# A change to a kernel

A Trainium2 kernel in raw Bass. Each change is traced through the code before it is run; then its result is given, and at the end why.

## The inputs

From the reference program:

~~~python
D_MODEL = 1024
BATCH = 1
SEQ = 256
DEPTH = 2
MIX_WIDTH = D_MODEL
GDN_HEADS = 4
GDN_HEAD_DIM = 128
GDN_WIDTH = GDN_HEADS * GDN_HEAD_DIM
GDN_CONV = 4
GDN_CHUNK = 64
NSA_HEADS = 8
NSA_KV_HEADS = 2
NSA_HEAD_DIM = 64
NSA_WIDTH = NSA_HEADS * NSA_HEAD_DIM
NSA_KV_WIDTH = NSA_KV_HEADS * NSA_HEAD_DIM
CMP_LEN = 32
CMP_STRIDE = 16
CMP_HIDDEN = 2 * NSA_HEAD_DIM
SEL_BLOCK = 64
N_SELECT = 16
WINDOW = 512
Q_BLOCK = 128
ROPE_THETA = 500000.0
ROT_DIM = NSA_HEAD_DIM // 4
D_FF = 2816
N_ADA = 9
NORM_EPS = 1e-6
IN_SIZES = (3 * GDN_WIDTH, GDN_WIDTH, GDN_HEADS, GDN_HEADS,
            NSA_WIDTH, NSA_KV_WIDTH, NSA_KV_WIDTH, NSA_KV_WIDTH,
            NSA_KV_WIDTH, NSA_KV_WIDTH, NSA_KV_WIDTH, 3 * NSA_HEADS)
IN_WIDTH = sum(IN_SIZES)
DEPTH_2 = 1
MLA_HEADS = 8
QK_NOPE = 64
QK_ROPE = 32
V_DIM = 64
Q_LORA = 384
KV_LORA = 256
ROPE_BASE = 10000.0
MLA_OUT = MLA_HEADS * V_DIM
RWKV_HEADS = 8
RWKV_HEAD = 64
RWKV_DIM = RWKV_HEADS * RWKV_HEAD
DECAY_LORA = 64
N_DIR = 2
def setup_inputs(seed=0):
    out = dict(first_inputs(seed))
    for name, value in second_inputs(seed + 1).items():
        if name != "x":
            out[name + "_2"] = value
    return out
def setup_inputs(seed=0):
    import zlib
    import numpy as np
    out = dict(_drawn_inputs(seed))
    spreads = {}
    factors = {'gdn_norm_g': 4.202,
     'cmp_pe_k': 4.237,
     'nsa_norm_g': 3.153,
     'norm_mix_g_2': 3.089,
     'q_norm_g_2': 8.0,
     'kv_norm_g_2': 4.82,
     'k_k_2': 25.93,
     'k_a_2': 2.877,
     'lnx_g_2': 43.56,
     'lnx_b_2': 58.6,
     'gate_b_2': 24.249,
     'router_expert_b_2': 51.6,
     'norm_final_g_2': 7.913,
     'norm_ffn_g_2': 8.0,
     'router_group_b_2': 8.0}
    for name, (base, spread) in spreads.items():
        noise = np.random.default_rng([zlib.crc32(name.encode()), seed]).standard_normal(out[name].shape)
        drawn = base * np.exp(spread * noise) if base else spread * noise
        out[name] = __import__('jax').numpy.asarray(drawn.astype(out[name].dtype))
    for name, factor in factors.items():
        out[name] = (out[name] * factor).astype(out[name].dtype)
    return out
~~~

## The kernel

This version passes the check below. Parts that the changes do not touch are left out, as marked.

~~~python
from contextlib import ExitStack
import numpy as np
import concourse.bass as bass
from concourse import mybir
F32 = mybir.dt.float32
I32 = mybir.dt.int32
ALU = mybir.AluOpType
ACT = mybir.ActivationFunctionType
AX_X = mybir.AxisListType.X
P = 128
D = 1024
KT = D // P
# ... lines 13 to 67 left out
def ada_before(call):
    return sum(n for _, _, n in ADA_CALLS[1:call])
# ... lines 70 to 74 left out
AFTER_FFN, AFTER_BACK = (1, 3, 4, 6), (2, 5, 8)
FOLDED = (1, 2, 3, 4, 5)
# ... lines 77 to 80 left out
    earlier = [m for m in NORMS_TO_H if m < n]
    if n in NORMS_SHIFTED and k in by_act:
        return "h_tile_act", len(by_act) * len(earlier) + by_act.index(k) + 1
    before = sum(len(BY_DVE) if m in NORMS_SHIFTED else KT for m in earlier)
# ... lines 85 to 100 left out
for _name, _n in (
    ("ident", P), ("ones", P), ("mean_d", P), ("inv_freq", 1), ("eps", 1), ("lnx_eps", 1), ("half_pi", 1), ("one", 1),
# ... lines 103 to 112 left out
def constants():
# ... lines 114 to 116 left out
    t["ident"] = (i == j)
# ... lines 118 to 254 left out
def build(nc, weights, experts_up, experts_down, params, consts, x_t, pos, out):
# ... lines 256 to 284 left out
    ps = ctx.enter_context(nc.psum_tensor("ps", [P, 8, 512], F32))
# ... lines 286 to 302 left out
    ident, ones, block_ones = const("ident"), const("ones"), const("block_ones")
# ... lines 304 to 402 left out
    def ada_front_pe(pe):
# ... lines 404 to 415 left out
        for m in range(4):
            mm = pe.matmul(bank(4, 4, 4)[:, m], mod_rows[:, m * P:(m + 1) * P], ident[:, 0:P:32], start=True, stop=True)
# ... lines 418 to 423 left out
    def ada_sums_pe(pe, call):
        pe.wait_ge(S("ada_used"), ada_before(call + 1))
        for r, groups, b, _ in ada_rounds(call):
# ... lines 427 to 430 left out
    def ada_turn_pe(pe, call):
        pe.wait_ge(S("mod_rows"), call + 1)
        for r, groups, _, rows in ada_rounds(call):
            n = 32 * groups
            for m in range(4):
                mm = pe.matmul(bank(7, 16, 4)[:, 4 * r + m, 0:groups], rows[0:n, m * P:(m + 1) * P], ident[0:n, 0:n:32],
# ... lines 437 to 463 left out
    def mod_dve(dve, call):
# ... lines 465 to 473 left out
        else:
            dve.wait_ge(S("ada_sums"), call + 1)
            for r, groups, _, _ in ada_rounds(call):
                part = slice(at + 16 * r, at + 16 * r + 4 * groups)
                by_group = lambda v: v.rearrange("p (g m) -> p g m", m=4)
                own_dve(dve.tensor_tensor(by_group(mod[:, part]), bank(7, 16, 4)[:, 4 * r:4 * r + 4, 0:groups].rearrange("p m g -> p g m"),
                                          by_group(bias[:, 16 * r:16 * r + 4 * groups]), ALU.add))
        for i in range(3):
            if at <= (3 * i + 1) * KT < at + width:
                scale = mod[:, (3 * i + 1) * KT:(3 * i + 2) * KT]
                gain = param("norm_g", (3 * l + i) * KT, KT)
                last = dve.scalar_tensor_tensor(mod_a[:, i, :], scale, 1.0, gain, ALU.add, ALU.mult)
            if at <= (3 * i + 2) * KT < at + width:
                gate = mod[:, (3 * i + 2) * KT:(3 * i + 3) * KT]
                last = dve.tensor_scalar(mod_g[:, i, :], gate, 1.0 if i == 1 else 0.5, None, ALU.mult)
        last.then_inc(S("mod_ready"), 1)
        dve.wait_ge(S("mod_ready"), call + 1)
    def squares(n):
        return h if n == 8 else sq
    def norm_bank(n):
        return 6
    def first_squares_act(act, n):
        for b in range(3):
            act.wait_ge(S("x_ready"), 4 * (n - 1) + b + 1)
            act.activation(sq[:, 2 * b:2 * b + 2, :], xt[:, 2 * b:2 * b + 2, :], ACT.Square).then_inc(S("sq_ready"), 1)
    def fold_squares_dve(dve, n, part):
        own_dve = own(dve, "dve_step")
        dve.wait_ge(S("sq_ready"), 5 * n + 2 + part)
        own_dve(dve.tensor_tensor(sq[:, 0:2], sq[:, 0:2], sq[:, 2 + 2 * part:4 + 2 * part], ALU.add))
        if part == 1:
            dve.tensor_tensor(sq[:, 0], sq[:, 0], sq[:, 1], ALU.add).then_inc(S("sq_folded"), 1)
    def norm_act(act, n, shift=None, call=None):
        if n in AFTER_BACK:
            act.activation(std[:, 2:3], eps_c, ACT.Sqrt)
        for b in range(3 if n in FOLDED and n in AFTER_FFN else 0, 5):
            tiles = slice(2 * b, 2 * b + 2) if b < 3 else slice(b + 3, b + 4)
            if n == 0:
                act.wait_ge(S("x_loaded"), 16)
            elif b != 3 or n not in AFTER_BACK + AFTER_FFN:
                act.wait_ge(S("x_ready"), 4 * (n - 1) + min(b + 1, 4))
            elif n in AFTER_FFN:
                act.wait_ge(S("x_half"), AFTER_FFN.index(n) + 1)
            else:
                act.wait_ge(S("back_added"), 4 * AFTER_BACK.index(n) + 4)
            act.activation(squares(n)[:, tiles, :], xt[:, tiles, :], ACT.Square).then_inc(S("sq_ready"), 1)
        act.wait_ge(S("ms_ready"), n + 1)
        act.activation(std[:, 0:TT], ps[:, norm_bank(n), 0:TT], ACT.Sqrt, bias=eps_c).then_inc(S("std_ready"), 1)
        if n == 0:
            rope_act(act)
        if shift is None:
            return
        act.wait_ge(S("mod_ready"), call + 1)
        by_act = [k for k in range(KT) if k not in BY_DVE]
        for k in by_act:
            act.wait_ge(S("h_scaled"), len(by_act) * NORMS_SHIFTED.index(n) + by_act.index(k) + 1)
            act.activation(h[:, k], h[:, k], ACT.Identity, bias=shift[:, k:k + 1]).then_inc(S("h_tile_act"), 1)
    pair_cols = rstd[:, 128:144].rearrange("p (k m) -> p k m", m=2)
    pair_gain, eps_squared = rstd[:, 144:152], rstd[:, 152:153]
    def pair_gains_dve(dve):
        own_dve = own(dve, "dve_step")
        dve.memset(eps_squared, EPS ** 2)
        dve.tensor_tensor(pair_gain, param("final_g"), param("norm_mix_g"), ALU.mult)
        dve.tensor_scalar(pair_cols[:, :, 0], param("final_g"), 0.0, 1.0 / D, ALU.mult, ALU.add)
        own_dve(dve.tensor_tensor(pair_cols[:, :, 1], param("final_g"), param("final_g"), ALU.mult))
        dve.tensor_scalar(pair_cols[:, :, 1], pair_cols[:, :, 1], EPS, 1.0 / D, ALU.add, ALU.mult).then_inc(S("pair_gains"), 1)
    def norm_pair_act(act):
        for b in range(5):
            tiles = slice(2 * b, 2 * b + 2) if b < 3 else slice(b + 3, b + 4)
            if b != 3:
                act.wait_ge(S("x_ready"), 4 * 5 + min(b + 1, 4))
            else:
                act.wait_ge(S("x_half"), AFTER_FFN.index(6) + 1)
            act.activation(sq[:, tiles, :], xt[:, tiles, :], ACT.Square).then_inc(S("sq_ready"), 1 if b < 4 else 6)
        act.wait_ge(S("ms_ready"), 8)
        act.activation(std[:, TT:2 * TT], bank(6, 256, TT)[:, 0:TT, 1], ACT.Sqrt, bias=eps_squared).then_inc(S("std_ready"), 1)
        act.activation(std[:, 0:TT], bank(6, 256, TT)[:, 0:TT, 0], ACT.Sqrt, bias=eps_c).then_inc(S("std_ready"), 1)
    def norm_pair_pe(pe):
        pe.wait_ge(S("pair_gains"), 1)
        for k in range(KT):
            if k % 2 == 0 or k == KT - 1:
                pe.wait_ge(S("sq_ready"), 5 * 6 + (k // 2 + 1 if k < KT - 1 else 5))
            for t in range(TT):
# ... lines 556 to 567 stand in the diff
        dve.wait_ge(S("root_spread"), 7)
        for k in range(KT):
            dve.scalar_tensor_tensor(h[:, k], xt[:, k], pair_gain[:, k:k + 1], ps[:, 5, 0:T], ALU.mult, ALU.mult).then_inc(S("h_tile_dve"), 1)
        dve.wait_ge(S("root_spread"), 8)
        wait_h(dve, 7)
        for k in range(KT):
# ... lines 574 to 594 stand in the diff
        root = ps[:, norm_bank(n), T:2 * T]
        dve.reciprocal(rstd[:, 0:TT], std[:, 0:TT]).then_inc(S("root_ready"), 1)
        if ada_call is not None:
            mod_dve(dve, ada_call)
        dve.wait_ge(S("root_spread"), n + 1 - (n > 8))
        for k in range(KT):
            to = (h if into is None else into)[:, k]
            if n in BEFORE_FFN and k in BY_DVE:
                to = bank(7, 2, T)[:, BY_DVE.index(k)]
            ins = dve.scalar_tensor_tensor(to, xt[:, k], gain[:, k:k + 1], root, ALU.mult, ALU.mult)
            if into is not None:
                if k % 2 == 1:
                    ins.then_inc(S("x_ready"), 1)
            elif shift is None:
                ins.then_inc(S("h_tile_dve"), 1)
            elif k in BY_DVE:
                own_dve(ins)
                dve.tensor_scalar(h[:, k], to, shift[:, k:k + 1], None, ALU.add).then_inc(S("h_tile_dve"), 1)
            else:
                ins.then_inc(S("h_scaled"), 1)
    def wait_h(eng, n, k=None):
        for t in (range(KT) if k is None else (k,)):
            name, count = h_tile_of(n, t)
            eng.wait_ge(S(name), count)
    def place(at, *dims):
        n = int(np.prod(dims))
        v = arena[:, at:at + n]
        names = "abcd"[:len(dims)]
        if len(dims) == 1:
            return v
        return v.rearrange(f"p ({' '.join(names)}) -> p {' '.join(names)}", **dict(zip(names[1:], dims[1:])))
    hid_all, hid_sums = place(9216, FT, T), place(14848, 4, FT // 2, P)
    up_sums = [place(20480 + 2048 * n, 4, KT // 2, P) for n in range(2)]
    down_sums = [place(20480 + 1024 * n, 4, 2, P) for n in range(4)]
    h_sums = sq.rearrange("p k n -> p (k n)").rearrange("p (s k n) -> p s k n", s=4, n=P)
    seven = [v.rearrange("p a (b n) -> p (a b) n", n=P) for v in (hidden, hid_raw)]
    seven_u = cst[:, N_CONSTS:N_CONSTS + T].rearrange("p (a n) -> p a n", n=P)
    FFN_UNITS = FT // 2
    FFN_LAST = tuple((d + 1) * FFN_UNITS - 1 for d in range(KT // 2))
    COMBINED = FT + KT // 2
    def ffn_order(j, d=None):
        p = (j if d is None else d) % 2
        x, y = bank(2 * p, 4, P), bank(2 * p + 1, 4, P)
        return x, y, bank(4, 4, P) if d == KT // 2 - 1 else y
    def ffn_pool(pool, first, call, norm):
        if norm:
            pool.wait_ge(S("x_ready"), 4 * norm)
        def four(to, a11, a12, a21, a22, n):
            pool.tensor_tensor(to[:, 0], a21, a22, ALU.add).then_inc(S("sum_one"), 1)
            pool.tensor_tensor(to[:, 2], a11, a21, ALU.subtract)
            pool.wait_ge(S("sum_one"), 44 * call + n + 1)
            pool.tensor_tensor(to[:, 1], to[:, 0], a11, ALU.subtract).then_inc(S("sum_two"), 1)
            pool.wait_ge(S("sum_two"), 44 * call + n + 1)
            pool.tensor_tensor(to[:, 3], a12, to[:, 1], ALU.subtract).then_inc(S("sums_ready"), 1)
        half = KT // 2
        for j in range(FT):
            g, v = first + 2 * j, first + 2 * j + 1
            if j >= 2:
                pool.wait_ge(S("chunk_used"), first + 2 * (j - 1))
            wait_chunk(pool, g)
            wait_chunk(pool, v)
            four(up_sums[j % 2], chunk(g)[:, 0:half], chunk(g)[:, half:], chunk(v)[:, 0:half], chunk(v)[:, half:], j)
        for c in range(FT):
            i = first + 2 * FT + c
            pool.wait_ge(S("chunk_used"), first + 2 * FT + (2 * (c // 2) - 2 if c < 4 else c - 3))
            wait_chunk(pool, i)
            w = chunk(i)
            four(down_sums[c % 4], w[:, 0:2], w[:, 2:4], w[:, 4:6], w[:, 6:8], FT + c)
    def ffn_pe(pe, first, call, norm):
        half = KT // 2
        def up(j, which):
            g, v, sums = chunk(first + 2 * j), chunk(first + 2 * j + 1), up_sums[j % 2]
            x, y, z = ffn_order(j)
            into, weight, moving = {
                1: (x[:, 0], g[:, 0:half], h[:, 0:half, 0:P]), 2: (x[:, 1], g[:, half:], h[:, half:, 0:P]),
                3: (z[:, 2], sums[:, 3], h[:, half:, P:T]), 4: (z[:, 3], v[:, half:], h_sums[:, 3]),
                5: (y[:, 0], sums[:, 0], h_sums[:, 0]), 6: (x[:, 2], sums[:, 1], h_sums[:, 2]),
                7: (y[:, 1], sums[:, 2], h_sums[:, 1])}[which]
            for k in range(half):
                if j == 0 and which in (1, 2):
# ... lines 675 to 757 left out
    def ffn_act(act, first, call, base, norm):
# ... lines 759 to 782 left out
        for d in range(KT // 2):
            if d == KT // 2 - 1 and norm + 1 in FOLDED:
# ... lines 785 to 793 left out
    def ffn_dve(dve, first, call, base, norm, gate_col):
# ... lines 795 to 869 left out
        for d in (2, 3):
            if d == 3 and norm + 1 in FOLDED:
# ... lines 872 to 920 left out
    def inv_p1_pe(pe, call, direction, level):
        v = inv_bufs(call)
        base, _ = inv_base(call)
# ... lines 924 to 940 left out
    def inv_xp_pe(pe, call, direction, level, b):
        v = inv_bufs(call)
        _, base_xx = inv_base(call)
# ... lines 944 to 1070 left out
    def layer_pe(pe, l):
# ... lines 1072 to 1134 left out
        def cmp_turn():
            by_dve("nsa", "cmp_p")
            for n in range(4):
                mm = pe.transpose(bank(6, 4, P)[:, n], cmp_p[:, 4 * n:4 * n + 4, :].rearrange("p r c -> p (r c)"), ident)
# ... lines 1139 to 1150 left out
        def turn(n, g):
# ... lines 1152 to 1157 left out
            for i in range(len(heads)):
                for t in range(qt + 1):
                    mm = pe.transpose(bank(6, 4, P)[:, t * len(heads) + i], at_p[:, g, i * nk + t * P:i * nk + (t + 1) * P], ident)
# ... lines 1161 to 1189 left out
        def at_spread():
            by_dve("nsa", "rn")
            for r in range(4):
                for t in range(TT):
                    for g in range(2):
                        at = 8 * t + 2 * r + g
                        mm = pe.matmul(bank(4 + r // 2, 2, T)[64 * g:64 * g + 64, r % 2, t * P:(t + 1) * P], at_rn[:, at:at + 1].broadcast_to((P, 64)), ident,
# ... lines 1197 to 1213 left out
        def qk_spread():
            by_dve("gdn", "rn")
            pe.wait_ge(S("proj_evac"), MIX * l + 23)
            for part in range(2):
                for hd in range(GDN_H):
                    for t in range(TT):
                        at = 8 * part + 4 * t + hd
                        mm = pe.matmul(bank(2 * part + hd // 2, 2, T)[:, hd % 2, t * P:(t + 1) * P], qk_rn[:, at:at + 1].broadcast_to((P, P)), ident,
                                       start=True, stop=True)
                mm.then_inc(S("gdn_by_pe"), 1)
        def products(c):
# ... lines 1225 to 1231 left out
            for hd in range(GDN_H):
                q, k = qkv[:, hd, tok], qkv[:, 4 + hd, tok]
                pe.matmul(bank(0, 4, P)[:, hd], log_a[:, c, hd:hd + 1].broadcast_to((P, P)), const("triu"), start=True, stop=True)
                pe.matmul(bank(1, 4, P)[:, hd], beta[:, c, hd:hd + 1].broadcast_to((P, P)), ident, start=True, stop=True)
# ... lines 1236 to 1238 left out
        def by_token():
            by_dve("gdn", "hats")
            by_act("gdn", "silu_v")
            for c in range(TT):
                for hd in range(GDN_H):
                    pe.transpose(bank(c, 4, P)[:, hd], qkv[:, 8 + hd, c * P:(c + 1) * P], ident)
            for hd in range(GDN_H):
                mm = pe.transpose(bank(2, 4, P)[:, hd], qkv[:, 4 + hd, 0:P], ident)
# ... lines 1247 to 1280 left out
        def o_spread():
            by_dve("gdn", "o_rn")
            for hd in range(GDN_H):
                for c in range(TT):
                    at = 4 * c + hd
                    mm = pe.matmul(bank(hd // 2, 2, T)[:, hd % 2, c * P:(c + 1) * P], o_rn[:, at:at + 1].broadcast_to((P, P)), ident, start=True, stop=True)
# ... lines 1287 to 1521 left out
    def layer_dve(dve, l):
# ... lines 1523 to 1580 left out
        for m, (a, b) in enumerate(((32, 112), (0, 80))):
            dve.tensor_tensor(cmp_pick[:, m], ident[:, a:a + 16], ident[:, b:b + 16], ALU.add)
# ... lines 1583 to 1674 left out
    def back_pe(pe, first, call, source, after=None):
# ... lines 1676 to 1686 left out
    def back_dve(dve, first, call, gate_col=None, gain=None):
        for j in range(KT):
# ... lines 1689 to 1700 left out
            if j in (4, 6) and BACK_NORMS[call] + 1 in FOLDED:
# ... lines 1702 to 1735 left out
    def mix_pe(pe):
# ... lines 1737 to 1766 left out
        def turn(n):
            by_dve(f"p{n}")
            for e in range(2):
                for t in range(TT):
                    mm = pe.transpose(bank(2 + n % 2, 4, P)[:, 2 * e + t], ml_p[:, n % 2, e, t * P:(t + 1) * P], ident)
            mm.then_inc(S("mix_by_pe"), 1)
        def values(n):
            pair, _ = mla_unit(n)
# ... lines 1775 to 1832 left out
        for ct in range(4):
            for c in range(TT):
                for e in range(2):
                    mm = pe.matmul(bank(6 + ct // 2, 2, T)[half_of[e], ct % 2, c * P:(c + 1) * P],
                                   kk_rn[:, ct, c, e:e + 1].broadcast_to((P, 64)), ident, start=True, stop=True)
# ... lines 1838 to 2035 left out
    for _n in range(CALLS):
        _next, _after, _last = _n + 1 < CALLS, _n + 2 < CALLS, _n - 1
        wkv_steps["pe"] += ([f"held{_n}"] if _n >= 2 else []) + ([f"lora{_n + 2}"] if _after else []) + ([f"u{_last}"] if _n >= 1 else []) \
            + (["tok1"] if _n == 0 else []) + ([f"y{_last}"] if _n >= 1 else []) + ([f"pairs{_n + 1}_0"] if _next else []) \
            + ([f"state{_last}"] if _n in (1, 2) else []) + ([f"pairs{_n + 1}_{i}" for i in range(1, 4)] + [f"w{_n + 1}", f"yv{_n + 1}"] if _next else []) \
# ... lines 2041 to 2062 left out
    def rwkv_pe(pe):
# ... lines 2064 to 2086 left out
        def v_turn():
            pe.wait_ge(S("mix_by_dve"), mix_count("mix_by_dve", "shifted"))
            for c in range(TT):
                for ct in range(4):
                    mm = pe.transpose(bank(c, 4, P)[:, ct], zf[:, 8 + ct, c * P:(c + 1) * P], ident)
# ... lines 2092 to 2121 left out
        def tok(n):
            by_dve(f"operands{n}")
            by_act(f"sig_a{n + 1}")
            for i, op in enumerate((b_op[n], k_op[n])):
                for ct in range(4):
                    mm = pe.transpose(bank(4 + i, 4, P)[:, ct], op[:, ct], ident)
            done(mm, f"tok{n}")
        def pairs(n, ct):
# ... lines 2130 to 2140 left out
            else:
                by_dve(f"pairs{n}_{ct - 1}")
# ... lines 2143 to 2146 left out
            done(mm, f"pairs{n}_{ct}")
# ... lines 2148 to 2230 left out
        for n in range(CALLS):
            call, d, _, _ = call_of(n)
# ... lines 2233 to 2263 left out
        for ct in range(4):
            for c in range(TT):
                for e in range(2):
                    at = 2 * ct + e
                    mm = pe.matmul(bank(2 + ct // 2, 2, T)[half_of[e], ct % 2, c * P:(c + 1) * P],
                                   bonus_sums[:, c, at:at + 1].broadcast_to((P, 64)), ident, start=True, stop=True)
# ... lines 2270 to 2293 left out
        for ct in range(4):
            for c in range(TT):
                for e in range(2):
                    mm = pe.matmul(bank(2 + ct // 2, 2, T)[half_of[e], ct % 2, c * P:(c + 1) * P],
                                   ln_rn[:, ct, c, e:e + 1].broadcast_to((P, 64)), ident, start=True, stop=True)
        done(mm, "spread")
    def rwkv_act(act):
# ... lines 2301 to 2365 left out
        for n in range(CALLS):
            call, d, _, _ = call_of(n)
# ... lines 2368 to 2392 left out
    def rwkv_pool(pool):
# ... lines 2394 to 2419 left out
        for n in range(CALLS):
            call, d, _, _ = call_of(n)
# ... lines 2422 to 2431 left out
    def rwkv_dve(dve):
# ... lines 2433 to 2478 left out
        def pairs(n, ct):
            d = n % 2
            masks = const("wkv_masks", 2 * 3, P)[:, 3 * d + 1:3 * d + 3, :].bitcast(I32)
            by_pe(f"pairs{n}_{ct}")
# ... lines 2483 to 2490 left out
            done(last, f"pairs{n}_{ct}")
# ... lines 2492 to 2535 left out
        for n in range(CALLS):
            call, d, _, _ = call_of(n)
# ... lines 2538 to 2596 left out
            own_dve(dve.tensor_tensor(yw[:, pair], yw[:, pair], bonus_v[:, pair], ALU.add))
            if half == 0:
                dve.wait_ge(S("chunk_used"), STREAM["gu"] + 1)
            dve.tensor_tensor(yw[:, pair], yw[:, pair], bank(6 + half, 2, T), ALU.mult).then_inc(S("rwkv_out"), 1)
    def merge_pe(pe):
        for j in range(KT):
            i = STREAM["br_rwkv"] + j // 2
            if j == 0:
                pe.wait_ge(S("branch_evac"), KT)
            elif j >= 2:
                pe.wait_ge(S("branch_evac"), KT + j - 1)
            if j % 2 == 0:
                wait_chunk(pe, i)
            for k in range(4):
                if j == 0 and k % 2 == 0:
                    pe.wait_ge(S("rwkv_out"), 1 + k // 2)
                mm = pe.matmul(bank(4 + j % 2, T), chunk(i)[:, 4 * (j % 2) + k], yw[:, k], start=(k == 0), stop=(k == 3))
            mm.then_inc(S("branch_tile" if j % 2 == 0 else "chunk_used"), 1)
        pe.wait_ge(S("branch_evac"), 2 * KT)
        back_pe(pe, STREAM["out"], DEPTH, sq, after=route_tiles_pe(pe))
    def merge_dve(dve):
        own_dve = own(dve, "dve_step")
        dve.wait_ge(S("gate_evac"), 16)
        for j in range(KT):
            if j % 2 == 0:
                dve.wait_ge(S("branch_tile"), 4 + j // 2 + 1)
            else:
                dve.wait_ge(S("chunk_used"), STREAM["br_rwkv"] + j // 2 + 1)
            own_dve(dve.tensor_tensor(mixed_part[:, j % 2], bank(4 + j % 2, T), gate_tile(KT + j), ALU.mult))
            dve.tensor_tensor(sq[:, j], branch[:, j], mixed_part[:, j % 2], ALU.add).then_inc(S("branch_evac"), 1)
        back_dve(dve, STREAM["out"], DEPTH, gain=param("norm_ffn_g"))
    def late(at, *dims):
        n = int(np.prod(dims))
        assert at + n <= N_TEMPS
        v = cst[:, TEMPS_AT + at:TEMPS_AT + at + n]
        names = "abcd"[:len(dims)]
        if len(dims) == 1:
            return v
        return v.rearrange(f"p ({' '.join(names)}) -> p {' '.join(names)}", **dict(zip(names[1:], dims[1:])))
    logits, shown = late(0, TT, 36), late(72, TT, 4)
    g_eq, g_at, g_hot, g_pen = (late(80 + 8 * n, TT, 4) for n in range(4))
    e_masked, e_eq, e_at, hot, e_pos, e_pos_v, e_weight = (late(112 + 64 * n, TT, 32) for n in range(7))
    e_hot, e_part = late(560, 2, TT, 32), late(688, 2, TT, 32)
    g_max, g_idx, g_sum, m1, m2, e_idx, e_gap, e_exp, e_w1 = (late(816 + 2 * n, TT) for n in range(9))
    e_w = late(836, 2, TT)
    spare, spare_sum, spare_end = late(840, N_EXP, T // SLOTS - 1), late(1064, N_EXP), late(1096, N_EXP)
    before, after = late(1128, QUAD * OVER, N_EXP), late(1640, QUAD * OVER)
    row_f, row = late(1656, QUAD * OVER), late(1672, QUAD * OVER).bitcast(I32)
    over_at, over_at_quad = late(1688, 2, TT), late(1692, OVER, 2, TT)
    slot_hot, slot_w = late(1708, 2, TT, P), late(2220, 2, TT, P)
    x_gain, logit_t = late(1708, KT, T), cos_t[:, :]
    slot_part = late(2732, TT, P)
    to_tok = late(2988, 2, T)
    h_tok = sq[:, :, :].rearrange("p a t -> p (a t)").rearrange("p (t d) -> p t d", t=TT)
    x_slot = h[:, 0:4, :].rearrange("p a (b s) -> p (a b) s", s=P)
    y_slot = h[:, 4:8, :].rearrange("p a t -> p (a t)")
    hid_slot, hid_feat = hidden[:, 0], hid_raw[:, 0].rearrange("p (a s) -> p a s", s=P)
    LOGITS_DONE, H_TURNED, POS_DONE = 1, 1, 6
    H_BANKS = (4, 5, 7, 0)
    GROUP_ARG, HOT_READY, GAP_READY, ROWS_READY = 1, 2, 3, 4
    H_TOK, GROUP_EXP, GAP_EXP = 4, 5, 6
    def route_tiles_pe(pe):
        def tile(k):
            wait_h(pe, 8, k)
            pe.matmul(ps[0:64, 6, 0:T], param("router_w", 36 * k, 64), x_gain[:, k], start=(k == 0), stop=(k == KT - 1))
            pe.wait_ge(S("sq_ready"), 5 * 8 + (k // 2 + 1 if k < KT - 1 else 5))
            mm = pe.matmul(ps[64:128, 6, 0:T], const("mean_d")[:, 0:64], squares(8)[:, k], start=(k == 0), stop=(k == KT - 1))
            if k == KT - 1:
                mm.then_inc(S("ms_ready"), 1)
        def after(j):
            for k in {2: (0, 1), 4: (2, 3), 6: (4, 5), 7: (6, 7)}.get(j, ()):
                tile(k)
        return after
    def route_pe(pe):
        pe.wait_ge(S("logits_out"), 1)
        for t in range(TT):
            mm = pe.transpose(bank(1, 4, P)[:, t], logit_t[:, t * P:(t + 1) * P], ident)
        mm.then_inc(S("route_by_pe"), 1)
        for t in range(TT):
            for b in range(2):
# ... lines 2677 to 2682 stand in the diff
        pe.matmul(ps[:, 2, 32:64], ones, hot[:, 0], start=False, stop=True)
# ... lines 2684 to 2689 stand in the diff
            tiles = slice(2 * b, 2 * b + 2) if b < 3 else slice(b + 3, b + 4)
            if b != 3:
                act.wait_ge(S("x_ready"), 4 * 7 + min(b + 1, 4))
            else:
                act.wait_ge(S("back_added"), 4 * AFTER_BACK.index(8) + 4)
            act.activation(squares(8)[:, tiles, :], xt[:, tiles, :], ACT.Square).then_inc(S("sq_ready"), 1)
        act.wait_ge(S("ms_ready"), 9)
        act.activation(logit_t, ps[:, 6, 0:T], ACT.Copy).then_inc(S("logits_out"), 1)
        act.wait_ge(S("route_by_pe"), LOGITS_DONE)
        act.activation(std[:, 0:TT], bank(1, 4, P)[:, 0:TT, 64], ACT.Sqrt, bias=eps_c).then_inc(S("std_ready"), 1)
    def route_act(act):
        act.wait_ge(S("root_ready"), 9)
        for b in range(4):
            act.wait_ge(S("route_by_pe"), H_TURNED + b + 1)
            act.activation(h_tok[:, b // 2, (b % 2) * 512:(b % 2 + 1) * 512], bank(H_BANKS[b]), ACT.Copy,
                           scale=rstd[:, b // 2:b // 2 + 1]).then_inc(S("route_by_act"), 1)
        act.wait_ge(S("route_by_dve"), GROUP_ARG)
        act.activation(shown[:, :, :], shown[:, :, :], ACT.Exp).then_inc(S("route_by_act"), 1)
        act.wait_ge(S("route_by_dve"), GAP_READY)
        act.activation(e_exp, e_gap, ACT.Exp).then_inc(S("route_by_act"), 1)
    def route_dve(dve):
        own_dve = own(dve, "dve_step")
        iota = const("iota")
        def first_largest(values, n, top, eq, at, idx, hot):
            own_dve(dve.tensor_reduce(top, values, AX_X, ALU.max))
            own_dve(dve.tensor_tensor(eq, values, bc(top, n, axis=2), ALU.is_equal))
            own_dve(dve.scalar_tensor_tensor(at, eq, -1000.0, bc(iota[:, 0:n], TT), ALU.mult, ALU.add))
            own_dve(dve.tensor_reduce(idx, at, AX_X, ALU.min))
            own_dve(dve.tensor_tensor(hot, at, bc(idx, n, axis=2), ALU.is_equal))
        dve.wait_ge(S("std_ready"), 9)
        dve.reciprocal(rstd[:, 0:TT], std[:, 0:TT]).then_inc(S("root_ready"), 1)
        dve.wait_ge(S("root_ready"), 9)
        for t in range(TT):
            last = dve.scalar_tensor_tensor(logits[:, t], bank(1, 4, P)[:, t, 0:36], rstd[:, t:t + 1], param("router_b"), ALU.mult, ALU.add)
        own_dve(last)
        groups, by_expert = logits[:, :, 0:N_GRP], logits[:, :, N_GRP:36]
        first_largest(groups, N_GRP, g_max, g_eq[:, :, :], g_at[:, :, :], g_idx, g_hot[:, :, :])
        dve.tensor_tensor(shown[:, :, :], groups, bc(g_max, N_GRP, axis=2), ALU.subtract).then_inc(S("route_by_dve"), 1)
        own_dve(dve.tensor_scalar(g_pen[:, :, :], g_hot[:, :, :], 1.0, BIG, ALU.subtract, ALU.mult))
        per = N_EXP // N_GRP
        for t in range(TT):
            last = dve.tensor_tensor(e_masked[:, t].rearrange("p (g e) -> p g e", e=per), by_expert[:, t].rearrange("p (g e) -> p g e", e=per),
                                     bc(g_pen[:, t], per, axis=2), ALU.add)
        own_dve(last)
        first_largest(e_masked[:, :, :], N_EXP, m1, e_eq[:, :, :], e_at[:, :, :], e_idx, e_hot[:, 0])
        own_dve(dve.scalar_tensor_tensor(e_masked[:, :, :], e_hot[:, 0], -BIG, e_masked[:, :, :], ALU.mult, ALU.add))
        first_largest(e_masked[:, :, :], N_EXP, m2, e_eq[:, :, :], e_at[:, :, :], e_idx, e_hot[:, 1])
        dve.tensor_tensor(hot[:, :, :], e_hot[:, 0], e_hot[:, 1], ALU.add).then_inc(S("route_by_dve"), 1)
        dve.tensor_tensor(e_gap, m2, m1, ALU.subtract).then_inc(S("route_by_dve"), 1)
        dve.wait_ge(S("route_by_dve"), HOT_READY)
        dve.wait_ge(S("route_by_pe"), POS_DONE)
        own_dve(dve.scalar_tensor_tensor(e_pos[:, :, :], bank(2, TT, N_EXP), 1.0, hot[:, :, :], ALU.add, ALU.mult))
        slot_hot_dve(dve, 0).then_inc(S("first_slots"), 1)
        dve.wait_ge(S("route_by_act"), GROUP_EXP)
        own_dve(dve.tensor_reduce(g_sum, shown[:, :, :], AX_X, ALU.add))
        dve.wait_ge(S("route_by_act"), GAP_EXP)
        own_dve(dve.tensor_scalar(e_w1, e_exp, 1.0, None, ALU.add))
        own_dve(dve.tensor_tensor(e_w1, e_w1, g_sum, ALU.mult))
        own_dve(dve.reciprocal(e_w[:, 0], e_w1))
        own_dve(dve.tensor_tensor(e_w[:, 1], e_w[:, 0], e_exp, ALU.mult))
        own_dve(dve.tensor_tensor(e_part[:, :, :, :], e_hot[:, :, :, :], bc(e_w[:, :, :], N_EXP, axis=3), ALU.mult))
        own_dve(dve.tensor_tensor(e_weight[:, :, :], e_part[:, 0], e_part[:, 1], ALU.add))
        dve.wait_ge(S("first_slots"), 1)
        slot_w_dve(dve, 0)
        slots_dve(dve, 1)
        own_dve(dve.tensor_tensor(spare[:, :, :], bc(ps[:, 3, 0:N_EXP], T // SLOTS - 1, axis=2), bc(const("thresholds"), N_EXP), ALU.is_gt))
        own_dve(dve.tensor_reduce(spare_sum, spare[:, :, :], AX_X, ALU.add))
        own_dve(dve.tensor_tensor_scan(spare_end, ones[:, 0:N_EXP], spare_sum, 0.0, ALU.mult, ALU.add))
        own_dve(dve.tensor_tensor(before[:, :, :], bc(spare_end, QUAD * OVER), bc(iota[:, 0:QUAD * OVER], N_EXP, axis=2), ALU.is_le))
        own_dve(dve.tensor_reduce(after, before[:, :, :], AX_X, ALU.add))
        own_dve(dve.tensor_scalar(row_f, after, float(P), const("iota_p"), ALU.mult, ALU.add))
        dve.tensor_copy(row, row_f).then_inc(S("route_by_dve"), 1)
        own_dve(dve.tensor_tensor(spare_end, spare_end, spare_sum, ALU.subtract))
        own_dve(dve.tensor_scalar(spare_end, spare_end, float(SLOTS), float(-SLOTS - 1), ALU.mult, ALU.add))
        dve.tensor_tensor(e_pos_v[:, :, :], e_pos[:, :, :], bc(spare_end, TT), ALU.add)
        own_dve(dve.tensor_scalar(e_eq[:, :, :], e_pos[:, :, :], SLOTS + 0.5, -1e6, ALU.is_lt, ALU.mult))
        own_dve(dve.tensor_tensor(e_pos_v[:, :, :], e_pos_v[:, :, :], e_eq[:, :, :], ALU.add))
        own_dve(dve.tensor_tensor(e_part[:, :, :, :], e_hot[:, :, :, :], bc(e_pos_v[:, :, :], 2), ALU.mult))
        own_dve(dve.tensor_reduce(over_at[:, :, :], e_part[:, :, :, :], AX_X, ALU.add))
        for j in range(OVER):
# ... lines 2770 to 2845 left out
    def moe_pe(pe):
# ... lines 2847 to 2876 left out
        def turn(n):
# ... lines 2878 to 2880 left out
            for j in range(2):
                mm = pe.transpose(ps[:, 5, j * P:(j + 1) * P], hid_slot[:, j * P:(j + 1) * P], ident)
            mm.then_inc(S("hid_turned"), 1)
            for t in range(TT):
                mm = pe.transpose(ps[:, 4, t * P:(t + 1) * P], slot_w[:, n % 2, t], ident)
# ... lines 2886 to 2959 left out
    with nc.Block() as block:
        @block.sync
        def _(sp):
# ... lines 2963 to 2968 left out
        def _(pe):
# ... lines 2970 to 2998 left out
        def _(act):
# ... lines 3000 to 3017 left out
        def _(pool):
# ... lines 3019 to 3025 left out
        def _(dve):
# ... lines 3027 to 3058 left out
~~~

## The check

Each version is built for the chip and then run in the instruction-level simulator with its race detector on. The run must end, and the outputs must be finite and agree with the reference within bounds. A version can fail by a data race, a semaphore race, a deadlock, NaN or inf, wrong values, a read of memory that it has not written, or a refusal by the build. The simulator fills memory that was never written with NaN and refuses most reads of bytes that still belong to an earlier tile.

## Change 1, to the kernel above

~~~diff
--- before.py
+++ after.py
@@ -556,12 +556,14 @@
                 mm = pe.matmul(bank(6, 256, TT)[:, t], sq[:, k, t * P:(t + 1) * P], pair_cols[:, k],
                                start=(k == 0 and t == 0), stop=(k == KT - 1), skip_group_check=True)
         mm.then_inc(S("ms_ready"), 2)
+        keep_pe(pe, 3)
         pe.wait_ge(S("root_ready"), 8)
         for which in (1, 0):
             for t in range(TT):
                 at = TT * which + t
                 mm = pe.matmul(bank(4 + which, TT, P)[:, t], rstd[:, at:at + 1].broadcast_to((P, P)), ident, start=True, stop=True)
             mm.then_inc(S("root_spread"), 1)
+        keep_pe(pe, 2)
     def norm_pair_dve(dve):
         dve.wait_ge(S("std_ready"), 8)
         dve.reciprocal(rstd[:, 0:2 * TT], std[:, 0:2 * TT]).then_inc(S("root_ready"), 2)
@@ -574,21 +576,30 @@
             ins = dve.scalar_tensor_tensor(xt[:, k], xt[:, k], param("final_g")[:, k:k + 1], ps[:, 4, 0:T], ALU.mult, ALU.mult)
             if k % 2 == 1:
                 ins.then_inc(S("x_ready"), 1)
+    def keep_pe(pe, n, b=0):
+        for _ in range(n):
+            pe.matmul(ps[:, b, P:2 * P], ident, ident, start=True, stop=True)
     def norm_pe(pe, n):
         for k in (0, KT - 2, KT - 1) if n in FOLDED else range(KT):
             if k == 0 and n in FOLDED:
                 pe.wait_ge(S("sq_folded"), FOLDED.index(n) + 1)
             elif k % 2 == 0 or k == KT - 1:
+                if n in FOLDED and n in AFTER_FFN and k == KT - 2:
+                    keep_pe(pe, 5)
                 pe.wait_ge(S("sq_ready"), 5 * n + (k // 2 + 1 if k < KT - 1 else 5))
             for t in range(TT):
                 mm = pe.matmul(ps[:, norm_bank(n), t:t + 1], squares(n)[:, k, t * P:(t + 1) * P], const("mean_d")[:, 0:1],
                                start=(k == 0 and t == 0), stop=(k == KT - 1), skip_group_check=True)
         mm.then_inc(S("ms_ready"), 1)
+        if n in FOLDED:
+            keep_pe(pe, 3)
     def spread_pe(pe, n):
         pe.wait_ge(S("root_ready"), n + 1)
         for t in range(TT):
             mm = pe.matmul(ps[:, norm_bank(n), T + t * P:T + (t + 1) * P], rstd[:, t:t + 1].broadcast_to((P, P)), ident, start=True, stop=True)
         mm.then_inc(S("root_spread"), 1)
+        if n in FOLDED:
+            keep_pe(pe, 4)
     def norm_dve(dve, n, gain, shift=None, into=None, ada_call=None):
         own_dve = own(dve, "dve_step")
         dve.wait_ge(S("std_ready"), n + 1)
@@ -2677,6 +2688,7 @@
                 for k in range(4):
                     mm = pe.transpose(bank(H_BANKS[2 * t + b], 4, P)[:, k], x_gain[:, 4 * b + k, t * P:(t + 1) * P], ident)
                 mm.then_inc(S("route_by_pe"), 1)
+        keep_pe(pe, 15, 2)
         pe.wait_ge(S("route_by_dve"), HOT_READY)
         pe.matmul(ps[:, 2, 0:32], const("strict"), hot[:, 0], start=True, stop=True)
         pe.matmul(ps[:, 2, 32:64], const("strict"), hot[:, 1], start=True, stop=False)
@@ -2684,6 +2696,7 @@
         for t in range(TT):
             mm = pe.matmul(ps[:, 3, 0:32], ones, hot[:, t], start=(t == 0), stop=(t == TT - 1))
         mm.then_inc(S("route_by_pe"), 1)
+        keep_pe(pe, 3, 1)
     def route_norm_act(act):
         act.activation(std[:, 2:3], eps_c, ACT.Sqrt)
         for b in range(5):
~~~

### Trace

1. Hunks in order.
- `norm_pair_pe`: 3 and then 2 dummy matmuls into `ps[:, 0, 128:256]`, after the `ms_ready` and `root_spread` increments.
- New `keep_pe(pe, n, b=0)`: ident times ident, start and stop both True, one 128-column fp32 output in bank `b`, no semaphore.
- `norm_pe`: 5 before the `sq_ready` wait at k=6 when n is 1, 3 or 4; 3 at the end for n=1..5. `spread_pe`: 4 at the end for n=1..5. All in bank 0.
- `route_pe`: 15 into bank 2 before the HOT_READY wait, and 3 into bank 1 after the last increment.

2. Legality. Output is 128 partitions by 128 fp32 = 512 bytes, inside one 2 KiB bank. Both operands are `ident` in SBUF, starting at partition 0. `spread_pe` already multiplies by `ident` at norm 0, before every new call, so its bytes are loaded and PE is past their load. `keep_pe` is defined after `norm_pair_pe` in `build`, but bodies run later in the Block, so the name is bound.

3. Semaphore counts. Increments hang on `mm`, and `keep_pe` does not assign the caller's `mm`. In each hunk `mm.then_inc` precedes `keep_pe` or belongs to a later matmul. No count moves, and no new wait exists, so no new cycle is possible.

4. Does `start=True` break an open group? The Trainium skill's PSUM page says `first_mm` clears the bits of the whole bank on the written quadrants. The five in `norm_pe` stand inside the open group of `norm_bank(n)`, which is bank 6; bank 0 is another zero region. In `route_pe`, the 15 in bank 2 precede `ps[:, 2, 0:32]` with start=True, and nothing is added between the start=False pair writing columns 32:64. The 3 in bank 1 follow bank 3's completed group. No printed group is cut.

5. The five early ones, n=1. Is bank 0 still read by the FFN's evacuation? `ffn_order(j, d)`: d=0 gives banks 0,1; d=1 gives 2,3; d=2 gives 0,1; d=3 gives 2,3 and z=4. PE has passed `sq_folded` at 1. That increment follows the fold with part=1, which waits `sq_ready` at 5*1+3 = 8. ACT's third first-squares waits `x_ready` at 4*0+3 = 3, the completion of d=2's output. The d=3 evacuation still running uses banks 2, 3, 4. For n=3 the wait is 18 with `x_ready` 11; for n=4 it is 23 and 15. Bank 0 of d=2 has been consumed before `sq_folded` rises, since its sums feed those tiles of `xt`. A concurrent read of d=3 misses bank 0 entirely.

6. The three at the end of `norm_pe`. At k=7 PE waits `sq_ready` at 5n+5. The last square, b=4, waits `x_ready` at 4(n-1)+4, and b=3 waits `x_half` or `back_added`. For n=2 that is `x_ready` 8 and `back_added` 4; for n=5 it is 20 and 8. Thus every evacuation of the preceding FFN or back projection is over, whatever banks the unprinted `back_pe` uses.

7. The four after `spread_pe`. They overlap DVE's scaling. DVE reads `root` in bank 6 and, before an FFN, writes and reads `bank(7, 2, T)`; `mod_dve` reads bank 7. ACT adds shifts in SBUF. None touches bank 0. Later phase matmuls into bank 0 are on the same PE, and the skill's TensorE page gives matmuls completion in program order, so a reader released by a later matmul sees its result, not the dummy's.

8. Could an adaLN partial sum sit in bank 0 across a norm? `ada_sums_pe` writes bank `b` from `ada_rounds`; the table, and the call sites of `ada_sums_pe`, are left out. The printed turn goes to bank 7, and FFN owns banks 0 to 4. Nothing printed places a live sum in bank 0; this stays unconfirmed.

9. `norm_pair_pe`. The first three follow the wait for `sq_ready` 35, set after `x_ready` 24, so the last FFN is fully added. `ms_ready` output is in bank 6, and the spreads use banks 5 and 4: `bank(4 + which, ...)`, which 1 then 0. DVE reads those two banks only, so the last two in bank 0 meet no reader there.

10. Route, bank 2. PE has passed `logits_out`, which ACT raises after `ms_ready` 9; that follows squares gated on `x_ready` 4*7+4 = 32 and `back_added`. All earlier merge and back reads are complete. Concurrent ACT copies read `H_BANKS` 4, 5, 7, 0, which explains a bank other than 0. ACT's Sqrt and DVE's logits read bank 1. DVE first reads bank 2 after `route_by_pe` reaches 6 = 1 + 4 + 1, raised by bank 3's last matmul, later on PE than all fifteen. So the fifteen share bank 2 with no other engine.

11. Route, bank 1, columns 128:256. These are exactly `bank(1, 4, P)[:, 1]`: token tile 1's logits in 0:36 and mean square at 64. Would the dummies destroy them early? PE has passed `route_by_dve` at HOT_READY = 2. DVE raised that after both logits instructions and `own_dve(last)`; those came after `std_ready` 9, raised by ACT's Sqrt, the sole other printed reader. Both readers have finished before the overwrite. Subsequent printed DVE reads are banks 2 and 3, and ACT's are the `H_BANKS`. Bodies of `slots_dve` and the moe phase are unprinted; PE's own bank 1 writes there come later in order.

12. Values. The dummies yield finite 0/1 data that no printed reader uses. No fault is found. The riskiest new access is the bank 1 overwrite of the token 1 logits, closed by the HOT_READY wait; next is the five in bank 0 beside the d=3 evacuation, closed by `sq_folded`. The residual doubt is the hidden adaLN bank and hidden call placement. The forecast is a pass.

Verdict before the run: it passes the check (chance of passing: 87 in 100).

### Result

The version passed the check.

## Why change 1 passed

A near version failed with a data race:

~~~text
PsumBankConflict: PSUM bank conflict (core 0): Activation READ(ps) and the earlier PE WRITE(ps) both use PSUM bank 6, partitions 0-31, and nothing orders them: the earlier instruction is PE instruction #1014 and engine Activation is only synchronized with PE instructions through #1011.
Prior Instruction I-1507 :  PE Matmult out=[dt.float32@ps_set+3200:[[4096, 128], [1, 128]]] in=[dt.float32@cst_set:[[5421, 128], [1, 128]], dt.float32@cst_set:[[5421, 128], [1, 128]]] start_tensor_calc=True stop_tensor_calc=True tile_size=(128, 128) tile_position=(0, 0) 
[cut]
~~~

From that version to this one:

~~~diff
--- before.py
+++ after.py
@@ -577,7 +577,7 @@
             if k % 2 == 1:
                 ins.then_inc(S("x_ready"), 1)
-    def keep_pe(pe, n):
+    def keep_pe(pe, n, b=0):
         for _ in range(n):
-            pe.matmul(ps[:, 6, P:2 * P], ident, ident, start=True, stop=True)
+            pe.matmul(ps[:, b, P:2 * P], ident, ident, start=True, stop=True)
     def norm_pe(pe, n):
         for k in (0, KT - 2, KT - 1) if n in FOLDED else range(KT):
@@ -2689,5 +2689,5 @@
                     mm = pe.transpose(bank(H_BANKS[2 * t + b], 4, P)[:, k], x_gain[:, 4 * b + k, t * P:(t + 1) * P], ident)
                 mm.then_inc(S("route_by_pe"), 1)
-        keep_pe(pe, 15)
+        keep_pe(pe, 15, 2)
         pe.wait_ge(S("route_by_dve"), HOT_READY)
         pe.matmul(ps[:, 2, 0:32], const("strict"), hot[:, 0], start=True, stop=True)
@@ -2697,5 +2697,5 @@
             mm = pe.matmul(ps[:, 3, 0:32], ones, hot[:, t], start=(t == 0), stop=(t == TT - 1))
         mm.then_inc(S("route_by_pe"), 1)
-        keep_pe(pe, 3)
+        keep_pe(pe, 3, 1)
     def route_norm_act(act):
         act.activation(std[:, 2:3], eps_c, ACT.Sqrt)
~~~

The easiest break is a filler matmul in a bank that ACT or DVE reads at that moment. After `mm.then_inc(S("ms_ready"), 1)` ACT is free to read `ps[:, norm_bank(n), 0:TT]`, with `norm_bank` returning 6. After `root_spread` DVE reads `root` in bank 6. The passing `keep_pe` writes `ps[:, b, P:2 * P]` with b=0.

The near version wrote `ps[:, 6, P:2 * P]`. Its message fits: 6·512 + 128 = 3200, the printed offset. ACT was synchronized through PE #1011 and the clash is #1014, the third instruction later, so likely the last of `keep_pe(pe, 3)` behind an `ms_ready` increment. The printed part of the message names neither the ACT instruction nor the norm.

The deciding rule is bank by quadrant, not columns: the message shows it, and the Trainium skill's PSUM page says the same of the chip. By that page, the five fillers in bank 6 would also have cleared the open group's bits, so the k=0 sum would be overwritten.

In the route, bank 0 is in `H_BANKS`, so 15 fillers go to bank 2, read by DVE only after `POS_DONE`. Three go over token tile 1's logits in bank 1, whose printed readers finished before `HOT_READY`.

The trace in hindsight. The forecast was right. Steps 5 to 7 decided the norms: bank 0 has no live reader there while bank 6 does. Steps 10 and 11 closed the route; their counts 32, 6 and 2 recount correctly, as do 8, 18 and 23 in step 5 and 35 and 24 in step 9.

Step 4 is false in "the start=False pair writing columns 32:64": the first matmul there has `start=True, stop=False`, and only the `ones` one has `start=False`. Its conclusion stands.

Step 8 rested on the left-out `ada_rounds` table, and steps 5, 6 and 11 partly on unprinted evacuation, `back_pe`, `slots_dve` and moe bodies. The pass settles those doubts for the simulator only.

To carry over. When filler matmuls are added to keep the PE busy, list for each insertion point which PSUM banks ACT and DVE may read or write after the last increment and which group is open; disjoint columns in such a bank do not help.
